# Low halves of the down-projection weights built by a ScalarE negation and an accumulating GpSimd DMA instead of a GpSimd subtract

A Trainium2 kernel in raw Bass, reviewed for correctness before it was run.

## The reference

~~~python
import jax, jax.numpy as jnp
from jax import lax
import numpy as np
D_MODEL = 1024
BATCH = 1
SEQ = 512
DEPTH = 1
D_PLE = 256
HEAD_DIM = 64
ROPE_DIM = HEAD_DIM // 4
ROPE_THETA = 500000.0
N_HEADS_A = 8
N_HEADS_B = 8
WIDTH_A = N_HEADS_A * HEAD_DIM
WIDTH_B = N_HEADS_B * HEAD_DIM
N_IDX_HEADS = 8
IDX_DIM = 64
TOPK_MAX = 256
Q_BLOCK = 128
EPS = 1e-6
NEG = -1e30
SPLITS = (WIDTH_A, HEAD_DIM, HEAD_DIM, WIDTH_A,
          N_IDX_HEADS * IDX_DIM, IDX_DIM, N_IDX_HEADS,
          WIDTH_B, WIDTH_B, WIDTH_B, N_HEADS_B, WIDTH_B)
D_IN = sum(SPLITS)
def _offsets():
    offs, acc = [], 0
    for w in SPLITS[:-1]:
        acc += w
        offs.append(acc)
    return offs
def rmsnorm(x, g):
    xf = x.astype(jnp.float32)
    y = xf * lax.rsqrt(jnp.mean(xf * xf, axis=-1, keepdims=True) + EPS) * g.astype(jnp.float32)
    return y.astype(x.dtype)
def partial_rope(x, pos):
    half = ROPE_DIM // 2
    freqs = ROPE_THETA ** (-jnp.arange(half, dtype=jnp.float32) / half)
    ang = pos.astype(jnp.float32)[:, None] * freqs[None, :]
    cos = jnp.cos(ang)[None, :, None, :]
    sin = jnp.sin(ang)[None, :, None, :]
    x1 = x[..., :half].astype(jnp.float32)
    x2 = x[..., half:ROPE_DIM].astype(jnp.float32)
    rot = jnp.concatenate([x1 * cos - x2 * sin, x2 * cos + x1 * sin], axis=-1).astype(x.dtype)
    return jnp.concatenate([rot, x[..., ROPE_DIM:]], axis=-1)
def to_blocks(t):
    B, S = t.shape[:2]
    t = t.reshape((B, S // Q_BLOCK, Q_BLOCK) + t.shape[2:])
    return jnp.moveaxis(t, 1, 0)
def from_blocks(t):
    t = jnp.moveaxis(t, 0, 1)
    return t.reshape((t.shape[0], t.shape[1] * t.shape[2]) + t.shape[3:])
def dsa_branch(qa, ka, va, qi, ki, wi):
    B, S = ka.shape[:2]
    topk = min(TOPK_MAX, S // 4)
    nb = S // Q_BLOCK
    key_pos = jnp.arange(S)
    scale = HEAD_DIM ** -0.5
    def block(args):
        blk, q_blk, qi_blk, wi_blk = args
        q_pos = blk * Q_BLOCK + jnp.arange(Q_BLOCK)
        causal = key_pos[None, :] <= q_pos[:, None]
        dots = jnp.einsum('bqhd,bsd->bqhs', qi_blk, ki)
        score = jnp.einsum('bqhs,bqh->bqs', jax.nn.relu(dots).astype(jnp.float32),
                           wi_blk.astype(jnp.float32))
        score = jnp.where(causal[None], score, -jnp.inf)
        _, sel = lax.top_k(score, topk)
        k_sel = jax.vmap(lambda k, i: k[i])(ka, sel)
        v_sel = jax.vmap(lambda v, i: v[i])(va, sel)
        logits = jnp.einsum('bqhd,bqkd->bhqk', q_blk, k_sel).astype(jnp.float32) * scale
        valid = sel <= q_pos[None, :, None]
        logits = jnp.where(valid[:, None], logits, NEG)
        probs = jax.nn.softmax(logits, axis=-1).astype(v_sel.dtype)
        return jnp.einsum('bhqk,bqkd->bqhd', probs, v_sel)
    out = lax.map(block, (jnp.arange(nb), to_blocks(qa), to_blocks(qi), to_blocks(wi)))
    return from_blocks(out)
def fox_branch(qb, kb, vb, log_f):
    B, S = qb.shape[:2]
    nb = S // Q_BLOCK
    key_pos = jnp.arange(S)
    scale = HEAD_DIM ** -0.5
    c = jnp.cumsum(log_f, axis=1)
    c_k = jnp.transpose(c, (0, 2, 1))
    def block(args):
        blk, q_blk, cq_blk = args
        q_pos = blk * Q_BLOCK + jnp.arange(Q_BLOCK)
        causal = key_pos[None, :] <= q_pos[:, None]
        logits = jnp.einsum('bqhd,bshd->bhqs', q_blk, kb).astype(jnp.float32) * scale
        logits = logits + jnp.transpose(cq_blk, (0, 2, 1))[..., None] - c_k[:, :, None, :]
        logits = jnp.where(causal[None, None], logits, NEG)
        probs = jax.nn.softmax(logits, axis=-1).astype(vb.dtype)
        return jnp.einsum('bhqs,bshd->bqhd', probs, vb)
    out = lax.map(block, (jnp.arange(nb), to_blocks(qb), to_blocks(c)))
    return from_blocks(out)
def first_inputs(seed: int = 0) -> dict:
    key = jax.random.key(seed)
    ks = jax.random.split(key, 14)
    f32 = jnp.float32
    nrm = lambda k, shape, fan_in: jax.random.normal(k, shape, f32) * (fan_in ** -0.5)
    x = jax.random.normal(ks[0], (BATCH, SEQ, D_MODEL), f32)
    p = jax.random.normal(ks[1], (DEPTH, BATCH, SEQ, D_PLE), f32)
    w_in = nrm(ks[2], (DEPTH, D_MODEL, D_IN), D_MODEL)
    b_forget = jax.random.uniform(ks[3], (DEPTH, N_HEADS_B), f32, 1.0, 5.0)
    w_branch_a = nrm(ks[4], (DEPTH, WIDTH_A, D_MODEL), WIDTH_A)
    w_branch_b = nrm(ks[5], (DEPTH, WIDTH_B, D_MODEL), WIDTH_B)
    w_merge = nrm(ks[6], (DEPTH, D_MODEL, 2 * D_MODEL), D_MODEL)
    w_out = nrm(ks[7], (DEPTH, D_MODEL, D_MODEL), D_MODEL)
    g_pre = 1.0 + 0.02 * jax.random.normal(ks[8], (DEPTH, D_MODEL), f32)
    g_post = 1.0 + 0.02 * jax.random.normal(ks[9], (DEPTH, D_MODEL), f32)
    w_ple = nrm(ks[10], (DEPTH, D_PLE, D_MODEL), D_PLE)
    w_ple_gate = nrm(ks[11], (DEPTH, D_MODEL, D_MODEL), D_MODEL)
    g_ple = 1.0 + 0.02 * jax.random.normal(ks[12], (DEPTH, D_MODEL), f32)
    return {"x": x, "p": p, "w_in": w_in, "b_forget": b_forget,
            "w_branch_a": w_branch_a, "w_branch_b": w_branch_b, "w_merge": w_merge,
            "w_out": w_out, "g_pre": g_pre, "g_post": g_post, "w_ple": w_ple,
            "w_ple_gate": w_ple_gate, "g_ple": g_ple}
def first_block(x, p, w_in, b_forget, w_branch_a, w_branch_b, w_merge, w_out,
              g_pre, g_post, w_ple, w_ple_gate, g_ple):
    B, S, _ = x.shape
    pos = jnp.arange(S)
    offs = _offsets()
    idx_scale = (N_IDX_HEADS ** -0.5) * (IDX_DIM ** -0.5)
    for i in range(DEPTH):
        h = rmsnorm(x, g_pre[i])
        proj = h @ w_in[i]
        (qa, ka, va, gate_a, qi, ki, wi, qb, kb, vb, fb, gate_b) = jnp.split(proj, offs, axis=-1)
        qa = partial_rope(qa.reshape(B, S, N_HEADS_A, HEAD_DIM), pos)
        ka = partial_rope(ka.reshape(B, S, 1, HEAD_DIM), pos).reshape(B, S, HEAD_DIM)
        qi = partial_rope(qi.reshape(B, S, N_IDX_HEADS, IDX_DIM), pos)
        ki = partial_rope(ki.reshape(B, S, 1, IDX_DIM), pos).reshape(B, S, IDX_DIM)
        wi = wi * idx_scale
        att_a = dsa_branch(qa, ka, va, qi, ki, wi).reshape(B, S, WIDTH_A)
        y_a = (att_a * jax.nn.silu(gate_a)) @ w_branch_a[i]
        log_f = jax.nn.log_sigmoid(fb.astype(jnp.float32) + b_forget[i].astype(jnp.float32))
        att_b = fox_branch(qb.reshape(B, S, N_HEADS_B, HEAD_DIM),
                           kb.reshape(B, S, N_HEADS_B, HEAD_DIM),
                           vb.reshape(B, S, N_HEADS_B, HEAD_DIM), log_f).reshape(B, S, WIDTH_B)
        y_b = (att_b * jax.nn.silu(gate_b)) @ w_branch_b[i]
        m_a, m_b = jnp.split(jax.nn.sigmoid(h @ w_merge[i]), 2, axis=-1)
        out = (m_a * y_a + m_b * y_b) @ w_out[i]
        x = x + rmsnorm(out, g_post[i])
        e = p[i] @ w_ple[i]
        gate = jax.nn.sigmoid(x @ w_ple_gate[i])
        x = x + rmsnorm(gate * e, g_ple[i])
    return x
ROPE_THETA_2 = 10000.0
BLOCK = 128
SWA_HEADS = 8
SWA_KV_HEADS = 2
SWA_GROUP = SWA_HEADS // SWA_KV_HEADS
WINDOW = 128
MLA_HEADS = 8
MLA_NOPE_DIM = 64
MLA_ROPE_DIM = 32
MLA_V_DIM = 64
MLA_QK_DIM = MLA_NOPE_DIM + MLA_ROPE_DIM
Q_LORA_RANK = 384
KV_LORA_RANK = 256
D_FF = -(-8 * D_MODEL // (3 * 256)) * 256
IN_SIZES = [
    SWA_HEADS * HEAD_DIM,
    SWA_KV_HEADS * HEAD_DIM,
    SWA_KV_HEADS * HEAD_DIM,
    Q_LORA_RANK,
    KV_LORA_RANK,
    MLA_ROPE_DIM,
    D_MODEL,
    D_MODEL,
]
IN_WIDTH = int(sum(IN_SIZES))
IN_OFFSETS = [int(v) for v in np.cumsum(IN_SIZES)[:-1]]
def rmsnorm_2(x, g):
    xf = x.astype(jnp.float32)
    xf = xf * lax.rsqrt(jnp.mean(xf * xf, axis=-1, keepdims=True) + EPS)
    return (xf * g.astype(jnp.float32)).astype(x.dtype)
def rope_tables(seq, dim):
    inv = ROPE_THETA_2 ** (-jnp.arange(0, dim, 2, dtype=jnp.float32) / dim)
    ang = jnp.arange(seq, dtype=jnp.float32)[:, None] * inv[None, :]
    return jnp.cos(ang)[:, None, :], jnp.sin(ang)[:, None, :]
def apply_rope(x, cos, sin):
    xf = x.astype(jnp.float32)
    x1, x2 = jnp.split(xf, 2, axis=-1)
    out = jnp.concatenate([x1 * cos - x2 * sin, x2 * cos + x1 * sin], axis=-1)
    return out.astype(x.dtype)
def swa_sink_attention(q, k, v, sinks):
    B, S = q.shape[0], q.shape[1]
    nb = S // BLOCK
    qb = q.reshape(B, nb, BLOCK, SWA_KV_HEADS, SWA_GROUP, HEAD_DIM)
    def band(t):
        tp = jnp.pad(t, ((0, 0), (BLOCK, 0), (0, 0), (0, 0)))
        tb = tp.reshape(B, nb + 1, BLOCK, SWA_KV_HEADS, HEAD_DIM)
        return jnp.concatenate([tb[:, :-1], tb[:, 1:]], axis=2)
    kw, vw = band(k), band(v)
    s = jnp.einsum('bnqhgd,bnkhd->bnhgqk', qb, kw,
                   preferred_element_type=jnp.float32) * (HEAD_DIM ** -0.5)
    qi = jnp.arange(BLOCK)[:, None]
    kj = jnp.arange(2 * BLOCK)[None, :]
    diff = qi - kj + BLOCK
    band_ok = (diff >= 0) & (diff < WINDOW)
    kpos = jnp.arange(nb)[:, None] * BLOCK + kj - BLOCK
    mask = band_ok[None] & (kpos >= 0)[:, None, :]
    s = jnp.where(mask[None, :, None, None], s, -jnp.inf)
    sink = sinks.astype(jnp.float32).reshape(1, 1, SWA_KV_HEADS, SWA_GROUP, 1, 1)
    m = jnp.maximum(jnp.max(s, axis=-1, keepdims=True), sink)
    p = jnp.exp(s - m)
    denom = jnp.sum(p, axis=-1, keepdims=True) + jnp.exp(sink - m)
    p = (p / denom).astype(v.dtype)
    o = jnp.einsum('bnhgqk,bnkhd->bnqhgd', p, vw)
    return o.reshape(B, S, SWA_HEADS * HEAD_DIM)
def mla_attention(q_nope, q_rope, k_nope, k_rope, v):
    B, S = q_nope.shape[0], q_nope.shape[1]
    nb = S // BLOCK
    scale = MLA_QK_DIM ** -0.5
    kpos = jnp.arange(S)
    def to_blocks(t):
        return jnp.moveaxis(t.reshape(B, nb, BLOCK, *t.shape[2:]), 1, 0)
    def one_block(args):
        qn, qr, n = args
        s = (jnp.einsum('bqhd,bkhd->bhqk', qn, k_nope, preferred_element_type=jnp.float32)
             + jnp.einsum('bqhr,bkr->bhqk', qr, k_rope, preferred_element_type=jnp.float32)) * scale
        qpos = n * BLOCK + jnp.arange(BLOCK)
        causal = kpos[None, :] <= qpos[:, None]
        s = jnp.where(causal[None, None], s, -jnp.inf)
        p = jax.nn.softmax(s, axis=-1).astype(v.dtype)
        return jnp.einsum('bhqk,bkhd->bqhd', p, v)
    o = lax.map(one_block, (to_blocks(q_nope), to_blocks(q_rope), jnp.arange(nb)))
    return jnp.moveaxis(o, 0, 1).reshape(B, S, MLA_HEADS * MLA_V_DIM)
def second_inputs(seed: int = 0) -> dict:
    key = jax.random.key(seed)
    ks = jax.random.split(key, 17)
    f32 = jnp.float32
    def w(k, shape, fan_in):
        return jax.random.normal(k, shape, f32) * (fan_in ** -0.5)
    def gain(k, shape):
        return 1.0 + 0.02 * jax.random.normal(k, shape, f32)
    L = DEPTH
    return {
        "x": jax.random.normal(ks[0], (BATCH, SEQ, D_MODEL), f32),
        "mix_norm_g": gain(ks[1], (L, D_MODEL)),
        "w_in": w(ks[2], (L, D_MODEL, IN_WIDTH), D_MODEL),
        "swa_sinks": 0.5 * jax.random.normal(ks[3], (L, SWA_HEADS), f32),
        "q_norm_g": gain(ks[4], (L, Q_LORA_RANK)),
        "w_uq": w(ks[5], (L, Q_LORA_RANK, MLA_HEADS * MLA_QK_DIM), Q_LORA_RANK),
        "kv_norm_g": gain(ks[6], (L, KV_LORA_RANK)),
        "w_ukv": w(ks[7], (L, KV_LORA_RANK, MLA_HEADS * (MLA_NOPE_DIM + MLA_V_DIM)), KV_LORA_RANK),
        "w_o_swa": w(ks[8], (L, SWA_HEADS * HEAD_DIM, D_MODEL), SWA_HEADS * HEAD_DIM),
        "w_o_mla": w(ks[9], (L, MLA_HEADS * MLA_V_DIM, D_MODEL), MLA_HEADS * MLA_V_DIM),
        "w_out": w(ks[10], (L, D_MODEL, D_MODEL), D_MODEL),
        "ffn_norm_g": gain(ks[11], (L, D_MODEL)),
        "w_gate": w(ks[12], (L, D_MODEL, D_FF), D_MODEL),
        "w_up": w(ks[13], (L, D_MODEL, D_FF), D_MODEL),
        "w_down": w(ks[14], (L, D_FF, D_MODEL), D_FF),
        "final_norm_g": gain(ks[15], (D_MODEL,)),
    }
def second_block(x, mix_norm_g, w_in, swa_sinks, q_norm_g, w_uq, kv_norm_g, w_ukv,
              w_o_swa, w_o_mla, w_out, ffn_norm_g, w_gate, w_up, w_down, final_norm_g):
    B, S = x.shape[0], x.shape[1]
    cos_a, sin_a = rope_tables(S, HEAD_DIM)
    cos_b, sin_b = rope_tables(S, MLA_ROPE_DIM)
    for l in range(DEPTH):
        h = rmsnorm_2(x, mix_norm_g[l])
        proj = h @ w_in[l]
        qa, ka, va, q_lat, kv_lat, k_r, g_a, g_b = jnp.split(proj, IN_OFFSETS, axis=-1)
        qa = apply_rope(qa.reshape(B, S, SWA_HEADS, HEAD_DIM), cos_a, sin_a)
        ka = apply_rope(ka.reshape(B, S, SWA_KV_HEADS, HEAD_DIM), cos_a, sin_a)
        va = va.reshape(B, S, SWA_KV_HEADS, HEAD_DIM)
        o_a = swa_sink_attention(qa, ka, va, swa_sinks[l])
        cq = rmsnorm_2(q_lat, q_norm_g[l])
        qb = (cq @ w_uq[l]).reshape(B, S, MLA_HEADS, MLA_QK_DIM)
        q_nope, q_rope = jnp.split(qb, [MLA_NOPE_DIM], axis=-1)
        q_rope = apply_rope(q_rope, cos_b, sin_b)
        ckv = rmsnorm_2(kv_lat, kv_norm_g[l])
        kvb = (ckv @ w_ukv[l]).reshape(B, S, MLA_HEADS, MLA_NOPE_DIM + MLA_V_DIM)
        k_nope, vb = jnp.split(kvb, [MLA_NOPE_DIM], axis=-1)
        k_rope = apply_rope(k_r[:, :, None, :], cos_b, sin_b)[:, :, 0, :]
        o_b = mla_attention(q_nope, q_rope, k_nope, k_rope, vb)
        y = jax.nn.sigmoid(g_a) * (o_a @ w_o_swa[l]) + jax.nn.sigmoid(g_b) * (o_b @ w_o_mla[l])
        x = x + y @ w_out[l]
        h = rmsnorm_2(x, ffn_norm_g[l])
        x = x + (jax.nn.silu(h @ w_gate[l]) * (h @ w_up[l])) @ w_down[l]
    return rmsnorm_2(x, final_norm_g)
def setup_inputs(seed=0):
    out = dict(first_inputs(seed))
    for name, value in second_inputs(seed + 1).items():
        if name != "x":
            out[name + "_2"] = value
    return out
def reference(
    x, p, w_in, b_forget, w_branch_a, w_branch_b, w_merge, w_out, g_pre, g_post, w_ple,
    w_ple_gate, g_ple, mix_norm_g_2, w_in_2, swa_sinks_2, q_norm_g_2, w_uq_2, kv_norm_g_2,
    w_ukv_2, w_o_swa_2, w_o_mla_2, w_out_2, ffn_norm_g_2, w_gate_2, w_up_2, w_down_2,
    final_norm_g_2,
):
    x = first_block(
        x, p, w_in, b_forget, w_branch_a, w_branch_b, w_merge, w_out, g_pre, g_post, w_ple,
        w_ple_gate, g_ple,
    )
    return second_block(
        x, mix_norm_g_2, w_in_2, swa_sinks_2, q_norm_g_2, w_uq_2, kv_norm_g_2, w_ukv_2,
        w_o_swa_2, w_o_mla_2, w_out_2, ffn_norm_g_2, w_gate_2, w_up_2, w_down_2, final_norm_g_2,
    )
_drawn_inputs = setup_inputs
def setup_inputs(seed=0):
    import zlib
    import numpy as np
    out = dict(_drawn_inputs(seed))
    spreads = {}
    factors = {'g_post': 4.427,
     'g_ple': 4.707,
     'mix_norm_g_2': 8.0,
     'swa_sinks_2': 182.463,
     'q_norm_g_2': 8.0,
     'kv_norm_g_2': 8.0,
     'ffn_norm_g_2': 5.708,
     'final_norm_g_2': 23.931}
    for name, (base, spread) in spreads.items():
        noise = np.random.default_rng([zlib.crc32(name.encode()), seed]).standard_normal(out[name].shape)
        drawn = base * np.exp(spread * noise) if base else spread * noise
        out[name] = __import__('jax').numpy.asarray(drawn.astype(out[name].dtype))
    for name, factor in factors.items():
        out[name] = (out[name] * factor).astype(out[name].dtype)
    return out
~~~

## The kernel before

This version passed the check below.

Parts that the change does not touch are left out, as marked.

~~~python
from contextlib import ExitStack
import numpy as np
import concourse.bass as bass
from concourse import mybir
F32 = mybir.dt.float32
F32R = mybir.dt.float32r
BF16 = mybir.dt.bfloat16
ALU = mybir.AluOpType
ACT = mybir.ActivationFunctionType
P = 128
S = 512
NB = S // P
D = 1024
KD = D // P
DH = 64
H = 8
WA = H * DH
TOPK = min(256, S // 4)
EPS = 1e-6
NEG = -1e30
TAKEN = -3e38
D_PLE = 256
QR, KVR, MR = 384, 256, 32
MQK = DH + MR
DFF = 2816
CH = 2048
O_QA, O_KA, O_GA, O_QI, O_KI = 0, 512, 640, 1152, 1664
O_QB, O_KB, O_VB, O_FB, O_GB = 1736, 2248, 2760, 3272, 3280
O2_Q, O2_KV, O2_QL, O2_KVL, O2_GA, O2_GB = 0, 512, 768, 1152, 1440, 2464
SM_W = 208
SM_KI, SM_WI, SM_FB, SM_KA, SM_VA = 0, 64, 72, 80, 144
_C = {}
# ... lines 33 to 37 left out
CST_W = _at
GV = {"pre": 0, "post": 8, "ple": 16, "mix": 24, "ffn": 32, "q": 40, "kv": 43}
GV_W = 45
X_PIECES = ((0, 1), (1, 2), (2, 4), (4, 6), (6, 8))
W_PIECES = ((0, 1), (1, 2), (2, 4), (4, 6), (6, 8))
WARM = 10
ROUNDED, REST = 0, 1
# ... lines 45 to 77 left out
def turned_angles():
    f = np.float32
    freqs = f(10000.0) ** (-np.arange(0, 64, 2, dtype=f) / f(64))
    ang = (np.arange(S).astype(f)[None, :] * np.tile(freqs.astype(f), 4)[:, None]).astype(f)
# ... lines 82 to 137 left out
CHUNKS, UNITS = plan_weights()
BY_DVE = [UNITS["ga"][0] + 1, UNITS["gb"][0] + 1, UNITS["pg0"][0], UNITS["sq"][0] + 1, UNITS["skv"][0],
          UNITS["kvl"][0], UNITS["kvl"][0] + 1, UNITS["ukv"][0]]
LAST_OF = {f + n - 1: name for name, (f, n, _, _) in UNITS.items()}
# ... lines 142 to 153 left out
ATT = {n: Attn(n, i, k) for i, (n, k) in enumerate((("fox", causal_keys), ("dsa", causal_keys),
                                                    ("swa", band_keys), ("mla", causal_keys)))}
NU = NB * H
SIDE = {"fox": ("ga", "qa"), "dsa": ("m0", "m1"), "swa": ("n0", "n1"), "mla": ("n2", "n3")}
# ... lines 158 to 161 left out
SIDE_ALL, SIDE_FROM = 32, 2
SIDE_NEXT = {"fox": 38, "dsa": 38, "swa": 36, "mla": 38}
SIDE_FIRST = {"fox": 8, "dsa": 8, "swa": 10, "mla": 8}
SIDE_TAIL = {"fox": ((29, 2),), "dsa": ((29, 2),), "swa": ((25, 1), (35, 2)), "mla": ((30, 1), (35, 1))}
SIDE_HI = {"fox": (20, 27), "dsa": (20, 27), "swa": (16, 24), "mla": (20, 27)}
SIDE_LO = {"fox": ((20, 21, 22, 23), (27, 28, 29, 30)), "dsa": ((20, 21, 22, 23), (27, 28, 29, 30)),
# ... lines 168 to 175 left out
PAIR_HI_AT, PAIR_LO_AT = {6: 2, 14: 3}, {6: 2, 14: 3}
ROUNDS_KA, ROUNDS_PAIR, ROUNDS_VB, ROUNDS_NEXT = 2, 7, 1, 1
PT_W = NB * (NB + 1)
RING = 5
LAG_R, LAG_T, LAG_HI, LAG_LO, LAG_PV = 2, 4, 4, 5, 8
# ... lines 181 to 231 left out
USE = plan_banks()
def build(nc, dram, out):
    ctx = ExitStack()
    with ctx:
        def sb(name, shape, dt=F32):
            return ctx.enter_context(nc.sbuf_tensor(name, shape, dt))
        def sem(name):
            return ctx.enter_context(nc.semaphore(name))
        def place(name, offset, shape, dt=F32):
            with ExitStack() as st:
                if offset:
                    st.enter_context(nc.sbuf_tensor("below_" + name, [P, int(offset * 256)], F32))
                return st.enter_context(nc.sbuf_tensor(name, shape, dt))
# ... lines 245 to 339 left out
        NF = DFF // P
# ... lines 341 to 350 left out
        bank = [ctx.enter_context(nc.psum_tensor(f"bank{i}", [P, S], F32)) for i in range(8)]
# ... lines 352 to 364 left out
        cum_rounded = sem("cum_rounded")
        logf_ready, cum_stored = sem("logf_ready"), sem("cum_stored")
        cum_landed = [sem(f"cum_landed{i}") for i in range(2)]
        lf_in, lf_ln = sem("lf_in"), sem("lf_ln")
        relued = sem("relued")
        qb_scaled = sem("qb_scaled")
        biased, exped = sem("biased"), sem("exped")
        u_mul, u_hi_ready, u_lo_ready = sem("u_mul"), sem("u_hi_ready"), sem("u_lo_ready")
        gate_ready = sem("gate_ready")
        split_hi, split_lo, v_lo_ready = sem("split_hi"), sem("split_lo"), sem("v_lo_ready")
        row_inv, scaled, sinked, p_hi = sem("row_inv"), sem("scaled"), sem("sinked"), sem("p_hi")
        pair_hi_ready, pair_lo_ready = sem("pair_hi_ready"), sem("pair_lo_ready")
        head_landed = [sem(f"head_landed{i}") for i in range(2)]
        mla_hi_ready, mla_lo_ready = sem("mla_hi_ready"), sem("mla_lo_ready")
        x_back, x_stored = sem("x_back"), sem("x_stored")
        sg_ready, z_ready = sem("sg_ready"), sem("z_ready")
        p_hi_ready, p_lo_ready = sem("p_hi_ready"), sem("p_lo_ready")
        x_new, y_ready = sem("x_new"), sem("y_ready")
        ql_sq, ql_r, ql_scaled = sem("ql_sq"), sem("ql_r"), sem("ql_scaled")
        c_hi_ready, c_lo_ready = sem("c_hi_ready"), sem("c_lo_ready")
        kr_split, q_roped = sem("kr_split"), sem("q_roped")
        ff_act, ff_prod, ff_hi, ff_lo = sem("ff_act"), sem("ff_prod"), sem("ff_hi"), sem("ff_lo")
        fin_ready, fin_sq, fin_rms, stored = sem("fin_ready"), sem("fin_sq"), sem("fin_rms"), sem("stored")
        fin_bias, fin_inv = sem("fin_bias"), sem("fin_inv")
        half_scaled = [sem(f"half_scaled{i}") for i in range(2)]
        dve_step, act_step = sem("dve_step"), sem("act_step")
        first_half_hi = sem("first_half_hi")
        last_gate, last_y, last_square = sem("last_gate"), sem("last_y"), sem("last_square")
        rows_moved = sem("rows_moved")
        rot_landed, q_hi_moved, q_lo_moved = sem("rot_landed"), sem("q_hi_moved"), sem("q_lo_moved")
        x_dram = nc.dram_tensor("x_scratch", (P, KD * S), F32, kind="Internal").ap()
        cum_dram = nc.dram_tensor("cum_scratch", (H, S), F32, kind="Internal").ap()
        def pair_hi(part, j):
            return ((tQ, tK), (oddQ, oddK))[j % 2][part][:, :].bitcast(F32R)
        def pair_lo(part, j):
            return (qbT, kbT)[part][:, j, :].bitcast(F32R)
        def att_done(name):
            b, n = USE[name + ".o"][H - 1]
            return emptied[b], n + 1
        def wait_filled(eng, stage, i):
            b, n = USE[stage][i]
            eng.wait_ge(filled[b], n + 1)
        def wait_emptied(eng, stage, i):
            b, n = USE[stage][i]
            eng.wait_ge(emptied[b], n + 1)
        def bank_of(stage, i):
            return bank[USE[stage][i][0]]
        def empties(ins, stage, i):
            ins.then_inc(emptied[USE[stage][i][0]], 1)
        def wait_used(eng, c):
            if c in LAST_OF:
                wait_filled(eng, LAST_OF[c], len(USE[LAST_OF[c]]) - 1)
            else:
                eng.wait_ge(w_used, sum(1 for i in range(c + 1) if i not in LAST_OF))
        def p_place(a, h, kb, b):
            if a.keys is band_keys:
                return 2 * NB * (h % 2) + kb + b
            return NB * kb + b if h % 2 == 0 else NB * NB - (NB + 1) * kb + b
        def p_order(a, h, b):
            k0, k1 = a.keys(b)
            return sorted(range(k0, k1), key=lambda kb: p_place(a, h, kb, b))
        def p_views(a, i, pt, part):
            h, b = a.units[i]
            at = [p_place(a, h, kb, b) for kb in p_order(a, h, b)]
            step = at[1] - at[0] if len(at) > 1 else 1
            return pt[:, part, at[0]:at[-1] + 1:step, :]
        def t_view(a, i):
            h, b = a.units[i]
            n = (a.keys(b)[1] - a.keys(b)[0]) * P
            return bank_of(a.name + ".t", i)[:, 0:n].rearrange("p (k q) -> p k q", q=P)
        def rows_of(h, half):
            return slice(DH // 2 * (h % 4), DH // 2 * (h % 4 + 1)), 2 * (h // 4) + half
        def qi_step(buf, k):
            return buf[:, k // 4, 512 * (k % 4):512 * (k % 4) + 512]
        def qi_ready(eng, part_, k):
            steps_ready, chunks_ready = ((qi_hi, w_hi_ready), (qi_lo, w_lo_ready))[part_]
            if k % 4 == 3:
                eng.wait_ge(chunks_ready, k // 4 + 1)
            else:
                eng.wait_ge(steps_ready, 3 * (k // 4) + k % 4 + 1)
        def qi_done(ins, part_, k):
            steps_ready, chunks_ready = ((qi_hi, w_hi_ready), (qi_lo, w_lo_ready))[part_]
            ins.then_inc(chunks_ready if k % 4 == 3 else steps_ready, 1)
        def summed(n, j):
            return 8 * (n - 1) + j - (1 if n > 3 or j == 8 and n == 3 else 0)
        def w_view(buf, c):
            per, n, _, _ = CHUNKS[c]
            return buf[:, c % 2, 0:per * n].rearrange("p (k n) -> p k n", n=n)
        landed, total = [], [0, 0]
        for c, (per, _, ps, _) in enumerate(CHUNKS):
            total[c % 2] += sum(16 * (per if heads > 1 else 1) for _, _, _, _, _, heads in ps) if c >= 2 else 0
            landed.append(total[c % 2])
        block = ctx.enter_context(nc.Block())
        @block.sync
        def _(sp_):
            sp_.dma_start(gv[:], dram["gains"]).then_inc(gains_landed, 16)
            xv = dram["xT"].rearrange("(k p) t -> p k t", p=P)
            def load(c):
                if c >= 2:
                    sp_.wait_ge(w_hi_ready, c - 1)
                    sp_.wait_ge(w_lo_ready, c - 1)
                per, n, ps, _ = CHUNKS[c]
                v = w_view(w_raw, c)
                for arr, r0, c0, w, off, heads in ps:
                    if heads > 1:
                        for k in range(per):
                            rows = dram[arr][0, r0 + k * P:r0 + (k + 1) * P, :].rearrange("p (h d) -> p h d", h=heads)
                            sp_.dma_start(v[:, k, :].rearrange("p (h d) -> p h d", h=heads),
                                          rows[:, :, c0:c0 + w]).then_inc(w_landed[c % 2], 16)
                        continue
                    src = dram[arr][0, r0:r0 + per * P, c0:c0 + w].rearrange("(k p) n -> p k n", p=P)
                    sp_.dma_start(v[:, :, off:off + w], src).then_inc(w_landed[c % 2], 16)
            def load_cum(h):
                sp_.dma_start(cB[:, h % 2, :], cum_dram[h:h + 1, :].broadcast_to([P, S])).then_inc(cum_landed[h % 2], 16)
            def stack_head(h):
                sp_.wait_ge(pair_hi_ready, 2 * (h // 2) + 2)
                sp_.wait_ge(pair_lo_ready, 2 * (h // 2) + 2)
                r = slice(DH * (h % 2), DH * (h % 2) + DH)
                hi, lo = ([f(p, h // 2)[r, :] for p in range(2)] for f in (pair_hi, pair_lo))
                for dst, top, bottom in ((fQ[:, h % 2, :], hi[0], lo[0]), (fK[:, h % 2, 0, :], hi[1], hi[1]),
                                         (fK[:, h % 2, 1, :], lo[1], lo[1])):
                    sp_.dma_start(dst[0:DH].bitcast(F32), top.bitcast(F32)).then_inc(head_landed[h % 2], 16)
                    sp_.dma_start(dst[DH:P].bitcast(F32), bottom.bitcast(F32)).then_inc(head_landed[h % 2], 16)
            arr, _, c0, w, _, _ = CHUNKS[0][2][0]
            for i in range(len(X_PIECES)):
                a, b = X_PIECES[i]
                sp_.dma_start(xT[:, a:b, :], xv[:, a:b, :]).then_inc(x_landed[i], 16)
                a, b = W_PIECES[i]
                src = dram[arr][0, a * P:b * P, c0:c0 + w].rearrange("(k p) n -> p k n", p=P)
                dst = w_raw[:, a // 4, 512 * (a % 4):512 * (a % 4) + 512 * (b - a)]
                sp_.dma_start(dst.rearrange("p (k n) -> p k n", n=w), src).then_inc(qi_landed[i], 16)
            sp_.dma_start(bfg[:], dram["b_forget"].broadcast_to([P, H])).then_inc(small_landed, 16)
# ... lines 497 to 540 left out
        def _(pool):
            pool.memset(ones[:], 1.0).then_inc(ones_ready, 1)
            next_chunk = [2]
            pool.wait_ge(w_lo_ready, 2)
            def lo_through(c_end):
                for c in range(next_chunk[0], min(c_end + 1, len(CHUNKS))):
                    n = CHUNKS[c][0] * CHUNKS[c][1]
                    if c == UNITS["pg0"][0] + 1:
                        pool.wait_ge(x_new, 5)
                    if c == UNITS["sq"][0] + 1:
                        pool.wait_ge(w_landed[c % 2], landed[c])
                        wait_used(pool, c - 2)
                        for q in range(2):
                            at = slice(q * n // 4, (q + 1) * n // 4)
                            if q == 1:
                                pool.wait_ge(y_ready, 8)
                            ins = pool.tensor_copy(w_hi[:, c % 2, at], w_raw[:, c % 2, at])
                        ins.then_inc(first_half_hi, 1)
                    if c in BY_DVE:
                        pool.wait_ge(w_lo_ready, c + 1)
                        next_chunk[0] = c + 1
                        continue
                    pool.wait_ge(w_hi_ready, c + 1)
                    pool.tensor_tensor(out=w_lo[:, c % 2, 0:n], in0=w_raw[:, c % 2, 0:n],
                                       in1=w_hi[:, c % 2, 0:n].bitcast(F32), op=ALU.subtract).then_inc(w_lo_ready, 1)
                    next_chunk[0] = c + 1
            for u, t, c in (("qb", qbT, UNITS["kb"][0] + 1), ("kb", kbT, UNITS["vb"][0])):
                lo_through(c)
                wait_emptied(pool, "norm1", 1)
                for j in range(NB):
                    wait_emptied(pool, u, j)
                    pool.tensor_tensor(out=t[:, j, :], in0=t[:, j, :], in1=rB[:], op=ALU.mult).then_inc(qb_scaled, 1)
            def lo_quarter(c, q):
                n = CHUNKS[c][0] * CHUNKS[c][1] // 4
                at = slice(q * n, q * n + n)
                if q == 0:
                    pool.wait_ge(w_hi_ready, c + 1)
                ins = pool.tensor_tensor(out=w_lo[:, c % 2, at], in0=w_raw[:, c % 2, at],
                                         in1=w_hi[:, c % 2, at].bitcast(F32), op=ALU.subtract)
                if q == 3:
                    ins.then_inc(w_lo_ready, 1)
                    next_chunk[0] = c + 1
            def scale_rows(name, sc_):
                a = ATT[name]
                for i in range(NU):
                    h, b = a.units[i]
                    n = (a.keys(b)[1] - a.keys(b)[0]) * P
                    pool.wait_ge(row_inv, a.index * NU + i + 1)
                    s = sc_[:, i % RING, 0:n]
                    pool.tensor_scalar(s, s, rsum[:, i:i + 1], 1.0, ALU.mult, ALU.mult).then_inc(scaled, 1)
                    if name == "fox" and i in PAIR_LO_AT:
                        split_pair(PAIR_LO_AT[i])
# ... lines 593 to 595 left out
                    if name == "mla" and b >= NB - 2 and h + 2 < H:
                        pool.wait_ge(scaled, a.index * NU + i + 1)
                        split_head(h + 2, (b - NB + 2,))
            def split_pair(j):
                for p, t in enumerate((qbT, kbT)):
                    pool.wait_ge(pair_hi_ready, 2 * j + p + 1)
                    pool.tensor_tensor(out=pair_lo(p, j), in0=t[:, j, :], in1=pair_hi(p, j).bitcast(F32),
                                       op=ALU.subtract).then_inc(pair_lo_ready, 1)
            def split_head(h, parts=(0, 1)):
                for p in parts:
                    t, m_, n = ((mqT, mQ, MQK), (mkT, mK, DH))[p]
                    pool.wait_ge(mla_hi_ready, 2 * h + p + 1)
                    pool.tensor_tensor(out=m_[0:n, h % 2, 1, :], in0=t[0:n, h, :],
                                       in1=m_[0:n, h % 2, 0, :].bitcast(F32), op=ALU.subtract).then_inc(mla_lo_ready, 1)
                    pool.wait_ge(mla_lo_ready, 2 * h + p + 1)
            lo_through(UNITS["vb"][0] + 1)
            pool.wait_ge(qb_scaled, 8)
            split_pair(0)
            lo_through(UNITS["ga"][0])
            split_pair(1)
            lo_through(UNITS["ga"][0] + 1)
            scale_rows("fox", sp)
            lo_through(UNITS["m0"][0] + 1)
            scale_rows("dsa", sp)
            lo_through(UNITS["n0"][0] + 1)
            scale_rows("swa", sc2)
            lo_through(UNITS["n2"][0])
            split_head(0)
            lo_through(UNITS["n2"][0] + 1)
            split_head(1)
            scale_rows("mla", sc2)
            lo_through(len(CHUNKS) - 1)
        @block.scalar
        def _(act):
            nxt = [2]
            def hi_through(c_end):
                for c in range(nxt[0], min(c_end + 1, len(CHUNKS))):
                    n = CHUNKS[c][0] * CHUNKS[c][1]
                    act.wait_ge(w_landed[c % 2], landed[c])
                    if c >= 2:
                        wait_used(act, c - 2)
                    act.activation(w_hi[:, c % 2, 0:n], w_raw[:, c % 2, 0:n], ACT.Copy).then_inc(w_hi_ready, 1)
                    nxt[0] = c + 1
            def ahead(unit):
                first, n, _, _ = UNITS[unit]
                hi_through(first + n)
            def evac(stage, i, dst, src=None, scale=1.0):
                wait_filled(act, stage, i)
                src = bank_of(stage, i)[:] if src is None else src
                empties(act.activation(dst, src, ACT.Copy, scale=scale), stage, i)
            def square(n, j, src):
                if summed(n, j) >= 2:
                    act.wait_ge(sum_ready, summed(n, j - 1))
                act.activation(sq[:, j % 2, :], src, ACT.Square).then_inc(sq_ready, 1)
            def rms(n):
                wait_filled(act, f"norm{n}", 0)
                empties(act.activation(rT[:], bank_of(f"norm{n}", 0)[:, 0:NB], ACT.Sqrt, scale=1.0 / D, bias=EPS),
                        f"norm{n}", 0)
            def hi_half(c, q):
                n = CHUNKS[c][0] * CHUNKS[c][1] // 2
                at = slice(q * n, q * n + n)
                if q == 0:
                    act.wait_ge(w_landed[c % 2], landed[c])
                    wait_used(act, c - 2)
                ins = act.activation(w_hi[:, c % 2, at], w_raw[:, c % 2, at], ACT.Copy)
                if q == 1:
                    ins.then_inc(w_hi_ready, 1)
                    nxt[0] = c + 1
                elif c in BY_DVE:
                    ins.then_inc(first_half_hi, 1)
# ... lines 666 to 673 left out
            def split_head(h):
                if h >= 2:
                    wait_filled(act, "mla.l", NB * (h - 1) - 1)
                for t, m_, n in ((mqT, mQ, MQK), (mkT, mK, DH)):
                    act.activation(m_[0:n, h % 2, 0, :], t[0:n, h, :], ACT.Copy).then_inc(mla_hi_ready, 1)
            def exps(name, sc_, pt, rows):
                a = ATT[name]
                scale = MQK ** -0.5 if name == "mla" else DH ** -0.5
                for i in range(NU + LAG_PV + 1):
                    if i > LAG_PV and (i - LAG_PV) % NB == 0:
# ... lines 684 to 686 left out
                        wait_filled(act, name + ".o", h)
                        act.activation(rows[:, :], bank_of(name + ".o", h)[DH:P, :], ACT.Copy).then_inc(rows_moved, 1)
                    if LAG_HI <= i < NU + LAG_HI:
                        u = i - LAG_HI
                        if u % NB == 0 and u >= 2 * NB:
                            wait_filled(act, name + ".o", u // NB - 2)
                        wait_filled(act, name + ".t", u)
                        act.activation(p_views(a, u, pt, 0), t_view(a, u), ACT.Copy).then_inc(p_hi, 1)
                    if 0 <= i < NU:
                        h, b = a.units[i]
# ... lines 697 to 715 left out
            def split_high(tm_, st, n_roped):
                act.wait_ge(roped, n_roped)
                for b in range(NB):
                    act.activation(st[:, b, :, 0:DH], tm_[:, b, :].rearrange("p (h d) -> p h d", h=H),
                                   ACT.Copy).then_inc(split_hi, 1)
            def once_high(dst, src):
                act.activation(dst, src, ACT.Copy).then_inc(split_hi, 1)
            def twice_high(dst, src):
                for c in range(2):
                    act.activation(dst[:, :, c * DH:(c + 1) * DH], src, ACT.Copy).then_inc(split_hi, 1)
            act.wait_ge(ones_ready, 1)
            act.activation(qs[:, 0, 0:1], ones[:, 0:1], ACT.Square)
            act.wait_ge(gains_landed, 16)
            for j in range(KD + 1):
                if j < KD:
                    act.wait_ge(x_landed[piece_of(X_PIECES, j)], 16)
                    act.activation(aH[:, j, :], xT[:, j, :], ACT.Copy, scale=gv[:, GV["pre"] + j:GV["pre"] + j + 1]).then_inc(a_hi_ready, 1)
                    act.wait_ge(qi_landed[piece_of(W_PIECES, j)], 16)
                    qi_done(act.activation(qi_step(w_hi, j), qi_step(w_raw, j), ACT.Copy), 0, j)
# ... lines 735 to 749 left out
            act.wait_ge(cst_landed, 32)
            act.activation(cum_table[:], tab("cum")[:, 3 * P:], ACT.Copy).then_inc(cum_rounded, 1)
            act.wait_ge(lf_in, 1)
            act.activation(lf[:, 1, :], lf[:, 1, :], ACT.Exp).then_inc(act_step, 1)
# ... lines 754 to 774 left out
            for b in range(NB):
                wait_filled(act, "vb", b)
                act.activation(vbS[:, b, :, 0, :], bank_of("vb", b)[:].rearrange("p (h d) -> p h d", h=H), ACT.Copy,
                               scale=rT[:, b:b + 1]).then_inc(split_hi, 1)
            for q in range(2):
                hi_half(UNITS["ga"][0] + 1, q)
# ... lines 781 to 791 left out
            for i in range(8):
                act.wait_ge(u_mul, i + 1)
                act.activation(uH[:, i, :], tmp[:, i % 2, :], ACT.Copy).then_inc(u_hi_ready, 1)
                if i == 3:
                    hi_through(UNITS["m2"][0] + 1)
# ... lines 797 to 806 left out
            def sums_high(base, y, z_hi, next_y, next_w):
                for t in range(KD):
# ... lines 809 to 812 left out
                    act.wait_ge(z_ready, base + t + 1)
                    act.activation(z_hi[t], y[:, t, :], ACT.Copy).then_inc(u_hi_ready, 1)
            sums_high(0, yA, z_hi1, "yb1", "wo0")
            for j in range(2):
                act.wait_ge(p_landed, 16)
                act.activation(pH[:, j, :], pr[:, j, :], ACT.Copy).then_inc(p_hi_ready, 1)
            for n in range(2):
                ahead(f"wo{n}")
# ... lines 821 to 830 left out
            for j in range(KD):
                act.wait_ge(x_new, j + 1)
                act.activation(aH[:, j, :], xT[:, j, :], ACT.Copy).then_inc(a_hi_ready, 1)
                if j == 1:
                    for i in range(NB):
# ... lines 836 to 864 left out
            for j in range(KD):
                act.wait_ge(x_new, 8 + j + 1)
                act.activation(aH[:, j, :], xT[:, j, :], ACT.Copy, scale=gv[:, GV["mix"] + j:GV["mix"] + j + 1]).then_inc(a_hi_ready, 1)
                square(4, j, xT[:, j, :])
            for q in range(2):
# ... lines 870 to 883 left out
            def move_high(at, to):
                act.wait_ge(split_hi, 5 * NB + 1)
                for h, half in moves[at:to]:
                    r, t = rows_of(h, half)
                    act.activation(sqS[DH // 2 * half:DH // 2 * (half + 1), h, :], qH[r, t, :].bitcast(F32), ACT.Copy).then_inc(q_hi_moved, 1)
            move_high(0, 8)
            act.wait_ge(roped, 6 + NB)
# ... lines 891 to 894 left out
            for n, (u, t, w) in enumerate((("ql", ql, QR), ("kvl", kvl, KVR))):
# ... lines 896 to 911 left out
                act.wait_ge(ql_sq, 4 * n + 4)
                act.activation(qs[:, n, 4:8], qs[:, n, 0:4], ACT.Sqrt, scale=1.0 / w, bias=EPS).then_inc(ql_r, 1)
            hi_through(UNITS["n0"][0] + 1)
            for stage, tiles, dst, g, base in (("t.cq", 3, cqH, "q", 0), ("t.ck", 2, ckH, "kv", 3)):
                for j in range(tiles):
                    wait_filled(act, stage, j)
                    act.activation(dst[:, j, :], bank_of(stage, j)[:], ACT.Copy,
                                   scale=gv[:, GV[g] + j:GV[g] + j + 1]).then_inc(c_hi_ready, 1)
            exps("swa", sc2, pT2, low_rows2)
            wait_emptied(act, "swa.t", NU - 1)
# ... lines 922 to 925 left out
            def values_high(b):
                wait_filled(act, "ukv", b)
                act.activation(mvS[:, b, :, 0, :], bank_of("ukv", b)[:].rearrange("p (h d) -> p h d", h=H),
                               ACT.Copy).then_inc(split_hi, 1)
            ahead("uqn")
            for j in range(NB):
# ... lines 932 to 954 left out
            for i in range(8):
                o = (oA, oB)[i // 4]
                act.wait_ge(*att_done("swa" if i < 4 else "mla"))
                act.activation(uH2[:, i, :], o[:, i % 4, :], ACT.Copy).then_inc(u_hi_ready, 1)
                if i == 3:
                    ahead("za0")
# ... lines 961 to 964 left out
            for j in range(KD):
                if j % 4 == 0:
                    ahead(f"wp{j // 4}")
                wait_emptied(act, f"wp{j // 4}", j % 4)
                act.activation(aH[:, j, :], xT[:, j, :], ACT.Copy, scale=gv[:, GV["ffn"] + j:GV["ffn"] + j + 1]).then_inc(a_hi_ready, 1)
                square(5, j, xT[:, j, :])
            hi_through(UNITS["f0"][0] + 1)
            rms(5)
            for f in range(DFF // 256):
# ... lines 974 to 977 left out
                for j in range(2):
                    t = 2 * f + j
                    act.wait_ge(ff_prod, t + 1)
                    act.activation(fH[:, t, :], fg[:, j, :], ACT.Copy).then_inc(ff_hi, 1)
            hi_through(len(CHUNKS) - 1)
            for b in range(NB):
                for half in range(2):
                    i = 2 * b + half
                    wait_filled(act, "down", i)
                    act.activation(sq[:, half, :], bank_of("down", i)[:], ACT.Square,
                                   accum_out=qs[:, half, b:b + 1]).then_inc(fin_sq, 1)
# ... lines 989 to 993 left out
                act.wait_ge(fin_ready, b + 1)
                act.activation(xr[:, b, 0:S], xr[:, b, 0:S], ACT.Copy, scale=qs[:, 1, 4 + b:5 + b]).then_inc(half_scaled[0], 1)
        @block.vector
        def _(dve):
# ... lines 998 to 1008 left out
            def add_sq(n, j):
# ... lines 1010 to 1014 left out
                else:
                    dve.wait_ge(sum_ready, summed(n, j))
                    dve.tensor_tensor(out=ssum[:], in0=ssum[:], in1=sq[:, j % 2, :], op=ALU.add).then_inc(sum_ready, 1)
            def rms(n, meanwhile=None):
                wait_emptied(dve, f"norm{n}", 0)
# ... lines 1020 to 1033 left out
            def rope_halves(x1, x2, cos, sin, t0, t1):
# ... lines 1035 to 1038 left out
                dve.tensor_tensor(out=x1, in0=x1, in1=t0, op=ALU.subtract)
                dve.tensor_tensor(out=x2, in0=x2, in1=t1, op=ALU.add).then_inc(roped, 1)
                ropes[0] += 1
                dve.wait_ge(roped, ropes[0])
# ... lines 1043 to 1115 left out
            def low_half(c, q):
                n = CHUNKS[c][0] * CHUNKS[c][1] // 2
                at = slice(q * n, q * n + n)
                if q == 0:
                    dve.wait_ge(w_lo_ready, c)
                    dve.wait_ge(first_half_hi, BY_DVE.index(c) + 1)
                else:
                    dve.wait_ge(w_hi_ready, c + 1)
                ins = dve.tensor_tensor(out=w_lo[:, c % 2, at], in0=w_raw[:, c % 2, at],
                                        in1=w_hi[:, c % 2, at].bitcast(F32), op=ALU.subtract)
                if q == 1:
                    ins.then_inc(w_lo_ready, 1)
            def split_low(tm_, st):
                for b in range(NB):
# ... lines 1130 to 1139 left out
            def blend(base, names, y, part, z_hi, z_lo, gates):
# ... lines 1141 to 1144 left out
                for half in range(2):
# ... lines 1146 to 1151 left out
                    for j in range(NB):
# ... lines 1153 to 1157 left out
                        dve.tensor_tensor(out=y[:, t, :], in0=y[:, t, :], in1=part[:, t % 2, :],
                                          op=ALU.add).then_inc(z_ready, 1)
                        if j >= 1:
                            low(t - 1)
# ... lines 1162 to 1290 left out
            def residual(n, gname, after, gnext):
                for j in range(9):
                    if j < 8:
# ... lines 1294 to 1302 left out
                        dve.tensor_tensor(out=xT[:, j, :], in0=xT[:, j, :], in1=tmp[:, j % 2, :],
                                          op=ALU.add).then_inc(x_new, 1)
                    if j >= 1:
                        low_x(n, j - 1, gnext)
# ... lines 1307 to 1464 left out
            for b in range(NB):
                dve.wait_ge(fin_sq, 2 * b + 1)
                dve.tensor_scalar(qs[:, 0, 4 + b:5 + b], qs[:, 0, b:b + 1], 1.0 / D, EPS,
                                  ALU.mult, ALU.add).then_inc(fin_bias, 1)
                mult(xr[:, b, low_at], bank_of("down", 2 * b)[:], gfin[:, low_at]).then_inc(fin_ready, 1)
                dve.wait_ge(fin_rms, b + 1)
                dve.reciprocal(qs[:, 1, 4 + b:5 + b], rT[:, b:b + 1]).then_inc(fin_inv, 1)
# ... lines 1472 to 1475 left out
        def _(pe):
# ... lines 1477 to 1497 left out
            def part(unit, c, j, in_hi, in_lo, token_major, in_ready, k_first, k0, k1, turn=(ROUNDED, REST)):
                first, n_chunks, total, n = UNITS[unit]
                if k0 == 0 and j == 0 and ROUNDED in turn:
                    pe.wait_ge(w_hi_ready, c + 1)
                    pe.wait_ge(w_lo_ready, c + 1)
                if c == first and k0 == 0 and ROUNDED in turn:
                    open_bank(unit, j)
# ... lines 1505 to 1780 left out
                return ((q[:, 0, qs_], k[:, 0, ks_]), (q[:, 0, qs_], k[:, 1, ks_]), (q[:, 1, qs_], k[:, 0, ks_]))
            attention("mla", mla_scores,
                      lambda h, kb: mvS[:, kb, h, :, :], sc2, pT2, "ukv")
            for n, u in enumerate(("za0", "zb0", "za1", "zb1")):
                gemm(u, uH2, uL2, False, u_from(None, 16 + 4 * (n % 2)), k_first=4 * (n % 2))
            for n in range(2):
                gemm(f"wp{n}", z_hi, z_lo, False, u_from(None, 24))
            first = UNITS["f0"][0]
            for k in range(CHUNKS[first][0]):
                for j in range(NB):
                    part("f0", first, j, aH, aL, False, a_ready(3), 0, k, k + 1)
            norm(5)
            for j in range(NB):
                part("f0", first + 1, j, aH, aL, False, a_ready(3), 0, 0, CHUNKS[first + 1][0])
                if j == 1:
                    spread(5)
            for f in range(1, DFF // 256):
                gemm(f"f{f}", aH, aL, False)
            for i in (4, 5, 6, 7, 0, 1, 2, 3):
                b, half = i // 2, i % 2
                o = open_bank("down", i)
                for j in range(4):
                    pe.matmul(o[:, j * P:(j + 1) * P], xT[:, 4 * half + j, b * P:(b + 1) * P], ident[:], start=(j == 0), stop=False,
                              is_transpose=True, skip_group_check=True)
            first, n_chunks, _, _ = UNITS["down"]
            for c in range(first, first + n_chunks):
                pe.wait_ge(w_hi_ready, c + 1)
                pe.wait_ge(w_lo_ready, c + 1)
                wh, wl = w_view(w_hi, c), w_view(w_lo, c)
                pe.wait_ge(ff_lo, min(2 * (c - first) + 2, NF))
                per = CHUNKS[c][0]
                for i in range(8):
                    b, half = i // 2, i % 2
                    tok, col = slice(b * P, (b + 1) * P), slice(512 * half, 512 * half + 512)
                    for k in range(per):
                        kk = (c - first) * per + k
                        for m, (l, r) in enumerate(((fH, wh), (fH, wl), (fL, wh))):
                            ins = pe.matmul(bank_of("down", i)[:], l[:, kk, tok], r[:, k, col],
                                            start=False, stop=(kk == NF - 1 and m == 2), skip_group_check=True)
                    if c == first + n_chunks - 1:
                        fills(ins, "down", i)
                if c != first + n_chunks - 1:
                    ins.then_inc(w_used, 1)
NAMES = ["w_in", "w_branch_a", "w_branch_b", "w_merge", "w_out", "w_ple", "w_ple_gate", "b_forget",
         "w_in_2", "swa_sinks_2", "w_uq_2", "w_ukv_2", "w_o_swa_2", "w_o_mla_2", "w_out_2", "w_gate_2",
         "w_up_2", "w_down_2"]
def kernel(**inputs):
    import concourse.bacc as bacc
    from concourse.bass_utils import run_bass_kernel_spmd
    order = ["g_pre", "g_post", "g_ple", "mix_norm_g_2", "ffn_norm_g_2", "q_norm_g_2", "kv_norm_g_2"]
    arrays = {n: np.ascontiguousarray(inputs[n]) for n in NAMES}
    arrays["gains"] = np.ascontiguousarray(
        np.concatenate([np.asarray(inputs[n]).reshape(-1, P).T for n in order], axis=1))
    arrays["final_norm_g_2"] = np.ascontiguousarray(np.asarray(inputs["final_norm_g_2"]).reshape(1, D))
    arrays["xT"] = np.ascontiguousarray(np.asarray(inputs["x"])[0].T)
# ... lines 1836 to 1840 left out
    dram = {n: nc.dram_tensor(f"in_{n}", a.shape, mybir.dt.from_np(a.dtype), kind="ExternalInput").ap()
            for n, a in arrays.items()}
    out = nc.dram_tensor("out_x", (1, S, D), F32, kind="ExternalOutput").ap()
# ... lines 1844 to 1847 left out
~~~

## The change

The low half of each down-projection weight chunk, `w_raw - w_hi`, no longer comes from a GpSimd `tensor_tensor` subtract. ScalarE writes `-w_hi` into `w_lo` straight after rounding the chunk, and a GpSimd-issued DMA then adds `w_raw` into it with `accum_op=ALU.add`. This takes the two-input elementwise pass off the GpSimd cores in the last stage. `turned_ready` hands each chunk from ScalarE to the DMA, and `down_lo` tells the TensorE and the weight loader that the low half is complete.

~~~diff
--- before.py
+++ after.py
@@ -388,8 +388,9 @@
         fin_bias, fin_inv = sem("fin_bias"), sem("fin_inv")
         half_scaled = [sem(f"half_scaled{i}") for i in range(2)]
         dve_step, act_step = sem("dve_step"), sem("act_step")
         first_half_hi = sem("first_half_hi")
+        turned_ready, down_lo = sem("turned_ready"), sem("down_lo")
         last_gate, last_y, last_square = sem("last_gate"), sem("last_y"), sem("last_square")
         rows_moved = sem("rows_moved")
         rot_landed, q_hi_moved, q_lo_moved = sem("rot_landed"), sem("q_hi_moved"), sem("q_lo_moved")
         x_dram = nc.dram_tensor("x_scratch", (P, KD * S), F32, kind="Internal").ap()
@@ -453,17 +454,23 @@
         landed, total = [], [0, 0]
         for c, (per, _, ps, _) in enumerate(CHUNKS):
             total[c % 2] += sum(16 * (per if heads > 1 else 1) for _, _, _, _, _, heads in ps) if c >= 2 else 0
             landed.append(total[c % 2])
+        d_first = UNITS["down"][0]
+        def lo_wait(eng, c):
+            if c < d_first:
+                eng.wait_ge(w_lo_ready, c + 1)
+            else:
+                eng.wait_ge(down_lo, 16 * (c - d_first + 1))
         block = ctx.enter_context(nc.Block())
         @block.sync
         def _(sp_):
             sp_.dma_start(gv[:], dram["gains"]).then_inc(gains_landed, 16)
             xv = dram["xT"].rearrange("(k p) t -> p k t", p=P)
             def load(c):
                 if c >= 2:
                     sp_.wait_ge(w_hi_ready, c - 1)
-                    sp_.wait_ge(w_lo_ready, c - 1)
+                    lo_wait(sp_, c - 2)
                 per, n, ps, _ = CHUNKS[c]
                 v = w_view(w_raw, c)
                 for arr, r0, c0, w, off, heads in ps:
                     if heads > 1:
@@ -623,9 +630,13 @@
             split_head(0)
             lo_through(UNITS["n2"][0] + 1)
             split_head(1)
             scale_rows("mla", sc2)
-            lo_through(len(CHUNKS) - 1)
+            lo_through(d_first - 1)
+            for c in range(d_first, len(CHUNKS)):
+                n = CHUNKS[c][0] * CHUNKS[c][1]
+                pool.wait_ge(turned_ready, c - d_first + 1)
+                pool.dma_start(w_lo[:, c % 2, 0:n], w_raw[:, c % 2, 0:n], accum_op=ALU.add).then_inc(down_lo, 16)
         @block.scalar
         def _(act):
             nxt = [2]
             def hi_through(c_end):
@@ -634,8 +645,12 @@
                     act.wait_ge(w_landed[c % 2], landed[c])
                     if c >= 2:
                         wait_used(act, c - 2)
                     act.activation(w_hi[:, c % 2, 0:n], w_raw[:, c % 2, 0:n], ACT.Copy).then_inc(w_hi_ready, 1)
+                    if c >= d_first:
+                        act.wait_ge(w_hi_ready, c + 1)
+                        act.activation(w_lo[:, c % 2, 0:n], w_hi[:, c % 2, 0:n].bitcast(F32), ACT.Copy,
+                                       scale=-1.0).then_inc(turned_ready, 1)
                     nxt[0] = c + 1
             def ahead(unit):
                 first, n, _, _ = UNITS[unit]
                 hi_through(first + n)
@@ -1804,9 +1819,9 @@
                               is_transpose=True, skip_group_check=True)
             first, n_chunks, _, _ = UNITS["down"]
             for c in range(first, first + n_chunks):
                 pe.wait_ge(w_hi_ready, c + 1)
-                pe.wait_ge(w_lo_ready, c + 1)
+                lo_wait(pe, c)
                 wh, wl = w_view(w_hi, c), w_view(w_lo, c)
                 pe.wait_ge(ff_lo, min(2 * (c - first) + 2, NF))
                 per = CHUNKS[c][0]
                 for i in range(8):
~~~

## The check

The check is the build for the chip, then a run in the instruction-level simulator with its race detector on. The run must end, and the outputs must be finite and agree with the reference within bounds. The ways it can end:

A. it passes
B. a data race: two accesses to the same memory (SBUF, PSUM or DRAM) that nothing orders, a PSUM bank conflict among them
C. a semaphore race: a wait that different increments can meet, or an increment or clear that is not ordered with a wait and can change what the wait sees
D. deadlock or hang: instructions wait on each other for ever, whether the build finds the cycle, the simulator stops, or the run times out
E. NaN or inf turns up in an output or on the way
F. wrong values: finite, but they differ from the reference by more than the check allows
G. a read of memory that was never written or still holds another tile's data, or an access out of bounds
H. the build refuses the kernel: no space, an operand or instruction that the hardware rules do not allow, or a check of the builder such as low-precision accumulation
I. the chip stops the program with an error

## The review, before the run

**Chunk geometry.** The PE waits `ff_lo` at `min(2 * (c - first) + 2, NF)` with NF = 22. Down therefore has 11 chunks of 2 × 1024 = 2048 elements per partition, which fits `CH`. `turned_ready` reaches 11 and `down_lo` reaches 176.

**`w_lo` reuse.** ScalarE writes `w_lo[:, c % 2]` after `wait_used(act, c - 2)`. PE has then finished with the slot, and PE had itself waited for the slot's previous writer. Safe.

**ScalarE read of `w_hi`.** `act.wait_ge(w_hi_ready, c + 1)` covers the same-engine read after write. A later overwrite of `w_hi` follows PE's use of the chunk, which follows the negation. Safe.

**DMA start.** `pool.wait_ge(turned_ready, c - d_first + 1)` orders the DMA after the negation. It also orders it, through ScalarE's `w_landed` wait, after the load of `w_raw`. The increments all come from ScalarE in order. Safe.

**`w_raw` reuse.** `load(c)` calls `lo_wait(sp_, c - 2)`, and the arithmetic is right: chunk d_first + 2 waits for 16. This holds only if 16 really means that the first DMA has landed.

**Old counter.** `w_lo_ready` now stops at `d_first`. The visible waits for down chunks, on SP and PE, both go through `lo_wait`. `lo_through(d_first - 1)` ends at the right chunk.

**Deadlock.** ScalarE gains only a wait on its own earlier increment. The GpSimd wait depends on ScalarE, which depends on loads and on PE two chunks back. No cycle is visible.

**Least trusted: `down_lo`.** It is one semaphore for all 11 DMAs, and PE waits for intermediate values 16, 32, 48 and so on. The question is whether DMA k+1 can be in flight when a wait for DMA k is pending.

DMA d_first + 1 needs `turned_ready >= 2`. That needs the chunk landed and `wait_used(act, d_first - 1)`, the fill of the last gate/up unit. PE passes that point before it reaches `lo_wait(pe, d_first)`. GpSimd does not wait on `down_lo` between issues.

Both DMAs can therefore be outstanding while PE waits for 16, and SP's wait for 16 before load d_first + 2 is exposed in the same way. In steady state DMA c is gated by PE's use of c − 2, so c − 1 and c remain unordered.

The Trainium skill's DMA page says a DMA's 16 increments come from engines that finish independently. Two DMAs in flight on one semaphore can fill each other's count, and sharing a queue does not order completion. Seven increments from one and nine from the other meet `>= 16` with neither complete.

PE could then multiply with `w_lo` still partly `-w_hi`, or SP could overwrite `w_raw` during the add. Real timing probably separates the DMAs, since a chunk costs PE 48 matmuls of 512 columns. An ordering check does not rely on that.

The rest of the kernel avoids the pattern. `w_landed[c % 2]`, `cum_landed[h % 2]` and `head_landed[h % 2]` are split by parity, and `x_landed[i]` and `qi_landed[i]` are split by piece. Two `down_lo` semaphores by chunk parity would close it, because DMA c + 2 follows PE's use of chunk c.

**Build risk.** `w_raw` is read as F32, while `w_lo` appears to be F32R, as the other writes to it suggest. The DMA then casts as well as accumulates. The skill allows each on the GpSimd queue, but the combination is not stated. Descriptor scratch for that queue is not visible either.

**Numerics.** `-w_hi` is exact in the rounded format, and adding `w_raw` in fp32 gives the same residual. If the source were rounded before the add, the low half would vanish and precision would drop; this is less likely.

Chances: A 19%, B 7%, C 55%, D 2%, E 1%, F 4%, G 1%, H 10%, I 1%.

Forecast: C

## The result

The version failed with a semaphore race.

~~~text
SemaphoreRace: Pool (I-1035) increments semaphore 205:down_lo from 16 to 32 and is not ordered after SP (I-445)'s wait for it >= 16, which can be met by Pool (I-1033) (incremented it to 16) and also by this update: on hardware the wait may pass after either.
~~~

## The repair

A later version passed the same check. Against the failing version:

~~~diff
--- before.py
+++ after.py
@@ -629,18 +629,20 @@
             lo_through(UNITS["n2"][0])
             split_head(0)
             lo_through(UNITS["n2"][0] + 1)
             split_head(1)
             scale_rows("mla", sc2)
             lo_through(d_first - 1)
             for c in range(d_first, len(CHUNKS)):
                 n = CHUNKS[c][0] * CHUNKS[c][1]
                 pool.wait_ge(turned_ready, c - d_first + 1)
+                if c > d_first:
+                    pool.wait_ge(down_lo, 16 * (c - d_first))
                 pool.dma_start(w_lo[:, c % 2, 0:n], w_raw[:, c % 2, 0:n], accum_op=ALU.add).then_inc(down_lo, 16)
         @block.scalar
         def _(act):
             nxt = [2]
             def hi_through(c_end):
                 for c in range(nxt[0], min(c_end + 1, len(CHUNKS))):
                     n = CHUNKS[c][0] * CHUNKS[c][1]
                     act.wait_ge(w_landed[c % 2], landed[c])
                     if c >= 2:
~~~

## Why

**The fault.** All the down-projection DMAs share one semaphore:

`pool.dma_start(w_lo[:, c % 2, 0:n], w_raw[:, c % 2, 0:n], accum_op=ALU.add).then_inc(down_lo, 16)`

`lo_wait` then reads intermediate totals of that semaphore as if each named one DMA: `eng.wait_ge(down_lo, 16 * (c - d_first + 1))`. That is sound only if DMA c + 1 cannot add to the count before DMA c has delivered all of its 16. In the failing version nothing guarantees this.

Before each DMA, GpSimd waits only on `turned_ready`. For the second DMA, c = d_first + 1, that means `turned_ready >= 2`. ScalarE gives the second increment once the chunk has landed, `wait_used(act, c - 2)` has passed and the chunk has been rounded and negated. Here c - 2 is d_first - 1, the last chunk before the down projection. None of these conditions depends on the first DMA having finished, so both DMAs can be in flight together.

**The message by arithmetic.** `down_lo` rises by 16 per DMA, so the update "from 16 to 32" is the second one, at c = d_first + 1. The update that took it to 16 is the first, at c = d_first.

SP waits for 16 exactly once: in `load(d_first + 2)`, through `lo_wait(sp_, c - 2)`. It is meant to show that the first DMA has finished reading `w_raw`, so that SP may load a new chunk into that slot. With both DMAs outstanding, increments of the second can help meet the wait, which is the tool's "can be met by Pool (I-1033) (incremented it to 16) and also by this update".

PE's `lo_wait(pe, c)` for the first down chunk waits for the same 16 and is exposed in the same way. The message names only SP.

The old form did not have this problem. Its low halves came from compute instructions, the last of each chunk adding 1 to `w_lo_ready` at completion. Where the increments moved between GpSimd and VectorE, waits such as `pool.wait_ge(w_lo_ready, c + 1)` and `dve.wait_ge(w_lo_ready, c)` put them in order.

**The repair.** Two lines are added before each DMA after the first:

`if c > d_first:`
`    pool.wait_ge(down_lo, 16 * (c - d_first))`

The DMA for chunk c is issued only after the preceding total is complete. By induction, at most one DMA on `down_lo` is in flight. A value of 16 · k can then be reached only through full completion of the first k DMAs, so each wait in `lo_wait` means what it says. This is a cure: the ambiguity is gone for SP and for PE, at every trip. The new wait cannot block for ever, since it asks only for a DMA that GpSimd has already issued.

The price is that the down DMAs no longer overlap one another. No timing is shown. Two semaphores by chunk parity would also fit: DMA c + 2 needs ScalarE's `w_landed` and `wait_used(act, c)`, and both lie behind the waits of SP and PE for chunk c. That variant was not run.

The ScalarE negation, `turned_ready` and the accumulating DMA itself are unchanged by the repair and pass with it.

**Not settled.** The run stopped at the ordering check, so no run shows wrong data from the overlap, nor whether the two DMAs really overlap under this kernel's timing.

## On a chip

Harm is possible on a chip: the Trainium skill's page "DMA: Bandwidth & Descriptors" says that two DMAs in flight on one semaphore can fill each other's count, and reports stale partitions seen on trn2 from this. By the code, PE could then multiply with `w_lo` rows that still hold `-w_hi`, or SP could load a new chunk into `w_raw` while the first add still reads it. Whether this kernel's timing would ever bring the two DMAs close enough is not shown.

## The review in hindsight

The review named the fault and the letter. The deciding step was to ask what gates the second DMA: "DMA d_first + 1 needs `turned_ready >= 2`", traced back through `wait_used(act, d_first - 1)`, which PE satisfies before it waits for the first DMA. It added that "GpSimd does not wait on `down_lo` between issues", and the repair supplies exactly that wait.

It also named the SP wait before load d_first + 2, which is the waiter in the tool's message, although its main account ran through PE. Comparison with `w_landed[c % 2]` and the other split semaphores supported the reading.

The build risk it rated at 10% did not occur: the run got past the build, and the same accumulating DMA passes in the repaired version. Its remark that "Real timing probably separates the DMAs" remains unproved either way. The fix it proposed, two semaphores by parity, differs from the one made and was not run.

## What to carry to other kernels

When work moves from a compute engine to a DMA, check the completion counter again: increments of compute instructions in order may share one semaphore, but DMA increments arrive from engines that finish independently. For each wait on an intermediate total, ask whether the next DMA on that semaphore can be issued before the previous one has completed. If it can, make the issuer wait for the previous total, as the repair here does, or give each in-flight slot its own semaphore and ask the same question of that one.
